# Two transformer blocks with attention, recurrence, retrieved experts and routed experts

A Trainium2 kernel in raw Bass, and a series of changes to it. Each change is traced through the code, then its result is given.

The first block mixes attention, a linear recurrence and a memory branch, then searches product keys and gathers expert rows; the second runs two attention layers, a dense feed-forward and eight routed experts. All engines run from one block with explicit semaphores, and PSUM products rotate through eight banks with `product_ready` counting them and `freed` returning them. In the expert-retrieval loop the pool engine gathers rows into `u_ring` and `v_ring` of eight slots each, the vector engine forms dot products, the scalar engine builds scaled identity matrices in `diag`, and the tensor engine sums rows in PSUM. One `region` of SBUF is laid out again for each phase, so semaphore counts also order one phase's last accesses before the next phase's first writes. The routed experts use counts that advance by a fixed amount per block, whether an expert runs or is skipped.

## The inputs

The reference program's inputs, by name, type and shape:

~~~text
x: float32 [1, 256, 1024]
mem: float32 [1, 256, 1024]
positions: int32 [1, 256]
g_mix: float32 [1, 1024]
g_mem: float32 [1, 1024]
w_in: float32 [1, 1024, 6400]
gate_b: float32 [1, 3072]
attn_sink: float32 [1, 6]
conv_w: float32 [1, 4, 768]
conv_b: float32 [1, 768]
lru_wr: float32 [1, 2, 6, 128, 128]
lru_br: float32 [1, 2, 768]
lru_wi: float32 [1, 2, 6, 128, 128]
lru_bi: float32 [1, 2, 768]
lru_lambda: float32 [1, 2, 768]
w_mem_kv: float32 [1, 1024, 1024]
p_attn: float32 [1, 768, 1024]
p_lru: float32 [1, 768, 1024]
p_mem: float32 [1, 512, 1024]
w_out: float32 [1, 1024, 1024]
g_ffn: float32 [1, 1024]
w_peer_q: float32 [1, 1024, 2048]
peer_sub_keys: float32 [1, 8, 2, 128, 128]
peer_u: float32 [1, 16384, 1024]
peer_v: float32 [1, 16384, 1024]
g_final: float32 [1024]
mem_2: float32 [1, 256, 1024]
positions_2: int32 [1, 256]
w_in_swa_2: float32 [1, 1024, 1408]
attn_sinks_2: float32 [1, 12]
w_in_fox_2: float32 [1, 1024, 2572]
b_forget_2: float32 [1, 12]
w_mem_kv_2: float32 [2, 1024, 512]
w_out_2: float32 [2, 1024, 1024]
ln_attn_g_2: float32 [2, 1024]
ln_attn_b_2: float32 [2, 1024]
w_ffn_in_2: float32 [1, 1024, 5632]
w_ffn_out_2: float32 [1, 2816, 1024]
w_router_2: float32 [1, 1024, 8]
b_router_2: float32 [1, 8]
w_exp_in_2: float32 [1, 8, 1024, 5632]
w_exp_out_2: float32 [1, 8, 2816, 1024]
ln_ffn_g_2: float32 [2, 1024]
ln_ffn_b_2: float32 [2, 1024]
~~~

## The kernel

This version passes the check below. Parts that the changes do not touch are left out, as marked.

~~~python
import math
from contextlib import ExitStack
import numpy as np
import concourse.bass as bass
from concourse import mybir
F32, I32, U32 = mybir.dt.float32, mybir.dt.int32, mybir.dt.uint32
ALU, ACT, AX = mybir.AluOpType, mybir.ActivationFunctionType, mybir.AxisListType
P = 128
S, D = 256, 1024
TILES, KD = S // P, D // P
HALVES = D // 512
EPS, LN_EPS = 1e-6, 1e-5
NEG = -1e30
THETA = 500000.0
AH, AKV, HD = 6, 2, 128
GROUP = AH // AKV
LW, LB = 768, 6
CONV = 4
MH = 4
PH, PK, TOPK = 8, 128, 16
PICKS = PH * TOPK
SH, SKV, MH2, HD2 = 12, 3, 4, 64
FF = 2816
FC = FF // P
NE = 8
ALPHA = 4.0 ** 0.25
SCALE2 = HD2 ** -0.5
C_Q, C_K, C_V, C_XL, C_GL, C_QM, C_G = 0, 6, 8, 10, 16, 22, 26
N_IN = 50
RING, UNIT = 6, KD * 512
BANKS = 8
UV = 8
COLS = {}
# ... lines 34 to 39 left out
N_COLS = _at
CONST = {}
# ... lines 42 to 46 left out
N_CONST = _at
def constants():
    c = np.zeros((P, N_CONST), np.float32)
    def put(name, value):
        at, n = CONST[name]
        c[:, at:at + n] = np.asarray(value, np.float32).reshape(P, n)
# ... lines 53 to 98 left out
HEADS = []
PEER_AT = "peer"
# ... lines 101 to 104 left out
    def transposed(tag):
        for k in range(KD):
            pr((tag, k), "scalar")
    def attention(kinds):
        base = len(heads)
        heads.extend(kinds)
        n = len(kinds)
        for i in range(n + 2):
            if i < n:
                pr(("S", base + i), "vector")
            if 1 <= i <= n:
                pr(("T", base + i - 1), "scalar")
            if i >= 2:
                pr(("V", base + i - 2), "vector")
        return base
# ... lines 120 to 193 left out
def two_blocks(nc, a):
    pl = make_plan()
    ctx = ExitStack()
    sem = lambda name: ctx.enter_context(nc.semaphore(name))
    sb = lambda name, n, dt=F32: ctx.enter_context(nc.sbuf_tensor(name, [P, n], dt))
    def cols_of(w, c0, n):
        return w.rearrange("(k p) n -> p k n", p=P)[:, :, c0:c0 + n]
    def rows_of(w, k0, nk):
        return w.rearrange("(k p) n -> p k n", p=P)[:, k0:k0 + nk, :]
# ... lines 203 to 237 left out
    OUT_ROWS = [3] * 6 + [4]
    e_units = [2] * (FC // 2) + [1] * len(OUT_ROWS)
    N_EU = len(e_units)
# ... lines 241 to 247 left out
    Y0 = PART0 + len(OUT_ROWS) - 1
    SUM0 = Y0 + HALVES
    N_EP = SUM0 + TILES * HALVES
    ring = sb("weight_ring", RING * UNIT)
# ... lines 252 to 254 left out
    C = lambda name: const[:, CONST[name][0]:sum(CONST[name])]
# ... lines 256 to 266 left out
    def cell(n):
        n_small[0] += n
        assert n_small[0] <= 96
        return small[:, n_small[0] - n:n_small[0]]
    REGION = 17920
    region = sb("region", REGION)
    top = [0]
    def area(n, inner=None, dt=None):
        v = region[:, top[0]:top[0] + n]
        top[0] += n
        assert top[0] <= REGION, top[0]
        if dt is not None:
            v = v.bitcast(dt)
        return v if inner is None else v.rearrange("p (a b) -> p a b", b=inner)
    def attention_scratch():
        return [area(512, S) for _ in range(2)], [area(512, S) for _ in range(2)], [area(512, S) for _ in range(2)]
# ... lines 283 to 292 left out
    pos_i = region[:, 6 * S:7 * S].bitcast(I32)
    top[0] = 0
    idx_all = area(TILES * PICKS, PICKS, I32)
    gate_all = area(TILES * PICKS, PICKS)
    stage = area(TILES * TOPK, TOPK, I32)
    u_dot, u_act, pick_w = area(TILES * TOPK, TOPK), area(TILES * TOPK, TOPK), area(TILES * TOPK, TOPK)
    NDIAG = 4
    diag = area(NDIAG * P, P)
    uv_base = top[0]
    u_ring, v_ring = area(UV * D, D), area(UV * D, D)
    top[0] = uv_base
    pq = area(2 * PH * S, S)
    sc = area(TILES * 2 * PH * PK).rearrange("p (t c k) -> p t c k", t=TILES, k=PK)
    sc_less = area(PK)
    top_v, top_u = area(2 * PH * TOPK, TOPK), area(2 * PH * TOPK, TOPK, U32)
    top_f = area(2 * PH * TOPK, TOPK)
    cand, cand_less = area(S), area(S)
    best, best_u = area(PICKS, TOPK), area(PICKS, TOPK, U32)
    half_u, half_f = area(2 * PICKS, PICKS, U32), area(2 * PICKS, PICKS)
    hot = area(PICKS * TOPK).rearrange("p (h k c) -> p h k c", h=PH, c=TOPK)
    key_f = area(2 * PICKS, PICKS)
    idx_f = area(PICKS)
    best_e = area(PICKS, TOPK)
    top[0] = 0
    attention_scratch()
    mem2T = region[:, REGION - KD * S:REGION].rearrange("p (k s) -> p k s", k=KD)
    q2, qm2 = area(SH // 2 * S, S), area(2 * S, S)
    kz = area(SH * S, S)
    kmz = area(MH2 * S, S)
    v2, vm2 = area(TILES * SH * HD2, SH * HD2), area(TILES * MH2 * HD2, MH2 * HD2)
    k_raw = area(2 * S, S)
    f_log, f_cum, f_tmp = area(S), area(S), area(S)
    ffT = region[:, 0:FC * S].rearrange("p (f s) -> p f s", f=FC)
    silu_ff = region[:, FC * S:(FC + 2) * S].rearrange("p (b s) -> p b s", b=2)
    assert (FC + 2) * S <= top[0] <= REGION - KD * S
    top[0] = 0
    pick = area(TILES * P, P)
    pickg = area(TILES * P, P)
    pickT = area(TILES * P, P)
    xeT = area(KD * P, P)
    silu_e = area(2 * 2 * P).rearrange("p (b f s) -> p b f s", b=2, f=2)
    geT = area(FC * P, P)
    ye = area(D)
    logits, r_gate, r_mask, r_slot, r_hot = (area(TILES * NE, NE) for _ in range(5))
# ... lines 337 to 345 left out
    psum = ctx.enter_context(nc.psum_tensor("psum", [P, BANKS, 512], F32))
    weight_in = [sem(f"weight_in{s}") for s in range(RING)]
    product_ready = sem("product_ready")
    freed = {"vector": sem("freed_by_vector"), "scalar": sem("freed_by_scalar")}
    x_in, const_in, mem_in, pos_in, mem2_in = (sem(n) for n in ("x_in", "const_in", "mem_in", "pos_in", "mem2_in"))
    row_in = [sem("row_in0"), sem("row_in1")]
    row_used = sem("row_used")
    vector_step, scalar_step, pool_step = sem("vector_step"), sem("scalar_step"), sem("pool_step")
    square_ready, root_ready, normed = sem("square_ready"), sem("root_ready"), sem("normed")
    angle_ready, table_ready, rope_ready = sem("angle_ready"), sem("table_ready"), sem("rope_ready")
    max_ready, exp_ready, probs_ready = sem("max_ready"), sem("exp_ready"), sem("probs_ready")
    lam_exp, lam_ready, conv_ready = sem("lam_exp"), sem("lam_ready"), sem("conv_ready")
    lru_at, lru_sq_in, lru_sq_out, lru_done = sem("lru_at"), sem("lru_sq_in"), sem("lru_sq_out"), sem("lru_done")
    merged = sem("merged")
    best_ready, best_exp = sem("best_ready"), sem("best_exp")
    search_done, staged, gathers = sem("search_done"), sem("staged"), sem("gathers")
    u_in, v_in = [sem(f"u_in{k}") for k in range(UV)], [sem(f"v_in{k}") for k in range(UV)]
    dots_done, gelu_done, weights_done, diag_done = (sem(n) for n in ("dots_done", "gelu_done", "pick_weights_done", "diag_done"))
    v_used, peer_sum, peer_added = sem("v_used"), sem("peer_sum"), sem("peer_added")
    zeros_ready, forget_exp, forget_e, cum_ready = (sem(n) for n in ("zeros_ready", "forget_exp", "forget_e", "cum_ready"))
    silu_ready, ff_ready, ff_out_used = sem("silu_ready"), sem("ff_ready"), sem("ff_out_used")
    router_exp, router_e, routed, picked = (sem(n) for n in ("router_exp", "router_e", "routed", "picked"))
    e_product = sem("expert_product")
    e_freed = {"vector": sem("expert_freed_by_vector"), "scalar": sem("expert_freed_by_scalar")}
    e_silu, pick_step = sem("expert_silu"), sem("pick_step")
    out_done = sem("out_done")
    rows_order = ["g_mem", "g_mix", "g_ffn", "g_final"]
    for layer in range(2):
# ... lines 374 to 377 left out
    def wait_product(eng, name):
        eng.wait_ge(product_ready, pl.nth[name])
        return psum[:, pl.bank[name], :]
    def wait_freed(eng, name):
        by, n = pl.freed[name]
        eng.wait_ge(freed[by], n)
    def wait_row(eng, i):
        eng.wait_ge(row_in[i % 2], 16 * (i // 2 + 1))
        return rows[:, i % 2, :]
    class Own:
        def __init__(self, eng, s):
            self.eng, self.s, self.n = eng, s, 0
        def __call__(self, ins):
            self.n += 1
            ins.then_inc(self.s, 1)
            self.eng.wait_ge(self.s, self.n)
    E_BANK = {G0: 4, G1: 5, PT: 6}
    for n in range(FC // 2):
        E_BANK[UP0 + n] = n % 4
    E_BANK[Y0], E_BANK[Y0 + 1] = 6, 7
    for n in range(TILES * HALVES):
        E_BANK[SUM0 + n] = 4 + n % 2
    E_BY = {G0: "scalar", G1: "scalar", PT: "scalar", Y0: "scalar", Y0 + 1: "scalar"}
    for j in list(range(UP0, PART0)) + list(range(SUM0, N_EP)):
        E_BY[j] = "vector"
    E_NTH, e_n = {}, {"vector": 0, "scalar": 0}
    for j in sorted(E_BANK):
        e_n[E_BY[j]] += 1
        E_NTH[j] = e_n[E_BY[j]]
    E_PREV = {}
    for j in E_BANK:
# ... lines 409 to 422 left out
    def _(sp):
# ... lines 424 to 437 left out
        def expert_loads(e, b, over):
            for j in range(N_EU):
# ... lines 440 to 442 left out
                else:
                    sp.wait_ge(e_product, b * N_EP + last_use(j - RING + N_EU) + 1)
                if j < FC // 2:
                    w = a["w_exp_in_2"][0][bass.ds(e, 1), :, :].rearrange("e (k p) n -> p (e k) n", p=P)
                    for half in range(2):
                        sp.dma_start(slot(s)[:, half * 8 * S:(half + 1) * 8 * S].rearrange("p (k n) -> p k n", k=KD),
                                     w[:, :, half * FF + S * j:half * FF + S * (j + 1)]).then_inc(weight_in[s], 16)
                else:
                    o = j - FC // 2
                    w = a["w_exp_out_2"][0][bass.ds(e, 1), :, :].rearrange("e (k p) n -> p (e k) n", p=P)
                    sp.dma_start(slot(s)[:, 0:OUT_ROWS[o] * D].rearrange("p (k n) -> p k n", n=D),
                                 w[:, 3 * o:3 * o + OUT_ROWS[o], :]).then_inc(weight_in[s], 16)
        def last_use(j):
            if j < FC // 2:
                return UP0 + j
            return PART0 + j - FC // 2 if j < N_EU - 1 else Y0 + 1
        def skip(b):
            for s in range(RING):
                sp.wait_ge(weight_in[s], b * per_expert[s] + pl.loaded[s])
                sp.sem_inc(weight_in[s], per_expert[s])
        each_expert(sp, expert_loads, skip)
        sp.wait_ge(normed, 8 * TILES)
# ... lines 465 to 467 left out
    def _(pool):
        own = Own(pool, pool_step)
        pool.dma_start(pos_i, a["positions"][0].partition_broadcast(P)).then_inc(pos_in, 16)
        def load_row(i):
            if i >= 2:
                pool.wait_ge(row_used, i - 1)
            name = rows_order[i]
            src = a[name[0]][name[1]] if isinstance(name, tuple) else (a[name] if name == "g_final" else a[name][0])
            pool.dma_start(rows[:, i % 2, :], src.partition_broadcast(P)).then_inc(row_in[i % 2], 16)
        for i in range(4):
            load_row(i)
        pool.wait_ge(search_done, TILES)
        with pool.Fori(0, PH) as h:
            for t in range(TILES):
                it = h * TILES + t
                pool.wait_ge(v_used, it * TOPK + 1)
                pool.tensor_copy(stage[:, t, :], idx_all[:, t, bass.ds(h * TOPK, TOPK)]).then_inc(staged, 1)
                pool.wait_ge(staged, it + 1)
                for k in range(TOPK):
                    if k >= UV:
                        pool.wait_ge(dots_done, it * TOPK + k - UV + 2)
                    else:
                        pool.wait_ge(dots_done, it * TOPK + 1)
                    pool.sem_inc(gathers, 1)
                    pool.indirect_dma_start(u_ring[:, k % UV, :], None, a["peer_u"][0],
                                            bass.IndirectOffsetOnAxis(stage[:, t, k:k + 1], 0)).then_inc(u_in[k % UV], 16)
                for k in range(TOPK):
                    if k >= UV:
                        pool.wait_ge(v_used, it * TOPK + k - UV + 2)
                        pool.sem_inc(gathers, 1)
                    pool.indirect_dma_start(v_ring[:, k % UV, :], None, a["peer_v"][0],
                                            bass.IndirectOffsetOnAxis(stage[:, t, k:k + 1], 0)).then_inc(v_in[k % UV], 16)
        pool.wait_ge(peer_added, 1 + HALVES * TILES * PH)
        pool.dma_start(mem2T[:, :, :], a["mem_2_T"].rearrange("(k p) s -> p k s", p=P)).then_inc(mem2_in, 16)
        pool.dma_start(pos_i, a["positions_2"][0].partition_broadcast(P)).then_inc(pos_in, 16)
        for i in range(4, len(rows_order)):
            load_row(i)
    @block.scalar
    def _(act):
        own = Own(act, scalar_step)
        def give(ins, name):
            ins.then_inc(freed["scalar"], 1)
            assert pl.freed[name] == ("scalar", give.n + 1), name
            give.n += 1
        give.n = 0
# ... lines 513 to 520 left out
        def root():
            n_root[0] += 1
            act.wait_ge(square_ready, n_root[0])
            act.activation(rstd, stat, ACT.Sqrt).then_inc(root_ready, 1)
        def transposed(tag):
            for k in range(KD):
                copy_out((tag, k), actT[:, k, :])
        def rope_tables(i):
            act.wait_ge(angle_ready, 2 * i + 1)
            act.activation(rope_sin, ang, ACT.Sin).then_inc(table_ready, 1)
            act.wait_ge(angle_ready, 2 * i + 2)
            act.activation(rope_cos, turns, ACT.Sin).then_inc(table_ready, 1)
        def attention(base, n):
            for i in range(n + 2):
                if i < n:
                    g = base + i
                    b = g % 2
                    kind, h = heads[g]
                    act.wait_ge(max_ready, g + 1)
                    for t in range(TILES):
                        ins = act.activation(p_buf[b][:, t, :], s_buf[b][:, t, :], ACT.Exp, bias=nmax[:, 2 * b + t:2 * b + t + 1],
                                             accum_out=esum[:, 2 * b + t:2 * b + t + 1])
                    if kind in ("self1", "swa"):
                        sink = col("sink" if kind == "self1" else "sink2", h)
                        ins = act.activation(esink[:, 2 * b:2 * b + 2], nmax[:, 2 * b:2 * b + 2], ACT.Exp, bias=sink)
                    ins.then_inc(exp_ready, 1)
                if 1 <= i <= n:
                    g = base + i - 1
                    copy_out(("T", g), pt_buf[g % 2])
# ... lines 550 to 592 left out
        transposed("h2T")
        for c in range(2 * PH):
            copy_out(("pq", c), pq[:, c, :])
        for t in range(TILES):
            for g in range(4):
                copy_out(("sc", t, g), sc[:, t, 4 * g:4 * g + 4, :])
        for t in range(TILES):
            for h in range(PH):
                n = t * PH + h
                act.wait_ge(best_ready, n + 1)
                act.activation(best_e[:, h, :], best[:, h, :], ACT.Exp, accum_out=esum[:, h % 4:h % 4 + 1]).then_inc(best_exp, 1)
        act.sem_inc(gelu_done, 1)
        act.sem_inc(diag_done, 1)
        with act.Fori(0, PH) as h:
            for t in range(TILES):
                it = h * TILES + t
                act.wait_ge(dots_done, it * TOPK + TOPK + 1)
                act.activation(u_act[:, t, :], u_dot[:, t, :], ACT.Gelu_apprx_tanh).then_inc(gelu_done, 1)
                act.wait_ge(weights_done, it + 1)
                for k in range(TOPK):
                    if k >= NDIAG:
                        act.wait_ge(v_used, it * TOPK + k - NDIAG + 2)
                    else:
                        act.wait_ge(v_used, it * TOPK + 1)
                    act.activation(diag[:, k % NDIAG, :], ident, ACT.Copy, scale=pick_w[:, t, k:k + 1]).then_inc(diag_done, 1)
        root()
        transposed("x2T")
        rope_tables(1)
        for layer in range(2):
            for t in range(TILES):
                copy_out(("vm2", layer, t), vm2[:, t, :])
            nk = SKV if layer == 0 else SH // 2
            for c in range(SH // 2 + nk):
# ... lines 626 to 632 left out
                else:
                    bank = wait_product(act, name)
                    j = 2 * (c - SH // 2)
                    act.wait_ge(zeros_ready, 2)
                    act.activation(kz[0:HD2, j, :], bank[0:HD2, 0:S], ACT.Copy)
                    give(act.activation(kz[HD2:P, j + 1, :], bank[HD2:P, 0:S], ACT.Copy), name)
            for t in range(TILES):
                if layer == 0:
# ... lines 641 to 653 left out
            if layer == 0:
                for f in range(FC):
                    bank = wait_product(act, ("ff", f))
                    if f >= 2:
# ... lines 658 to 664 left out
        def wait_e(j, b):
            act.wait_ge(e_product, b * N_EP + j + 1 + N_EP)
            return psum[:, E_BANK[j], :]
        def expert(e, b, over):
            for j in (G0, G1):
                act.activation(xeT[:, 4 * j:4 * j + 4, :], wait_e(j, b).rearrange("p (k s) -> p k s", k=4), ACT.Copy)\
                   .then_inc(e_freed["scalar"], 1)
            act.activation(pickT[:, :, :], wait_e(PT, b)[:, 0:TILES * P].rearrange("p (t s) -> p t s", t=TILES), ACT.Copy)\
               .then_inc(e_freed["scalar"], 1)
            for n in range(FC // 2):
                bank = wait_e(UP0 + n, b).rearrange("p (f g s) -> p f g s", f=2, g=2)
                act.wait_ge(e_freed["vector"], b * e_n["vector"] + (e_n["vector"] + E_NTH[UP0 + n - 2] if n >= 2
                            else E_NTH[PART0 - 1 - n]))
                act.activation(silu_e[:, n % 2, :, :], bank[:, :, 0, :], ACT.Silu).then_inc(e_silu, 1)
            for h in range(HALVES):
                act.activation(ye[:, 512 * h:512 * h + 512], wait_e(Y0 + h, b), ACT.Copy).then_inc(e_freed["scalar"], 1)
        def skip(b):
            act.wait_ge(e_freed["scalar"], b * e_n["scalar"] + e_n["scalar"])
            act.sem_inc(e_freed["scalar"], e_n["scalar"])
            act.wait_ge(e_silu, b * (FC // 2))
            act.sem_inc(e_silu, FC // 2)
        act.sem_inc(e_freed["scalar"], e_n["scalar"])
        each_expert(act, expert, skip)
        root()
    @block.tensor
    def _(pe):
        def begin(name):
            i = pl.nth[name] - 1
            if i >= BANKS:
                wait_freed(pe, pl.products[i - BANKS])
            return psum[:, pl.bank[name], :]
        def end(ins, name):
            assert pl.nth[name] == end.n + 1, name
            end.n += 1
            ins.then_inc(product_ready, 1)
        end.n = 0
        def unit(name, nk, n, at=0):
            s, count = pl.unit[name]
            pe.wait_ge(weight_in[s], count)
            return slot(s)[:, at:at + nk * n].rearrange("p (k n) -> p k n", k=nk)
# ... lines 705 to 721 left out
        def turn(name, rot, src, after):
            wait_freed(pe, after)
            end(pe.matmul(begin(name)[:, 0:S], C(rot), src, start=True, stop=True), name)
        def attention(base, n, queries, keys, values):
            for i in range(n + 2):
                if i < n:
                    g = base + i
                    kind, h = heads[g]
                    bank = begin(("S", g))
                    for t in range(TILES):
                        fox = kind == "fox"
                        ins = pe.matmul(bank[:, t * S:(t + 1) * S], queries(kind, h)[:, t * P:(t + 1) * P], keys(kind, h),
                                        start=True, stop=not fox)
                        if fox:
                            ins = pe.matmul(bank[:, t * S:(t + 1) * S], ident[0:SH, h:h + 1].to_broadcast([SH, P]), f_cum[0:SH, :],
                                            start=False, stop=True)
                    end(ins, ("S", g))
                if 1 <= i <= n:
                    g = base + i - 1
                    pe.wait_ge(probs_ready, g + 1)
                    bank = begin(("T", g))
                    for k in range(TILES):
                        for t in range(TILES):
                            ins = pe.transpose(bank[:, k * S + t * P:k * S + (t + 1) * P], p_buf[g % 2][:, t, k * P:(k + 1) * P], ident)
                    end(ins, ("T", g))
                if i >= 2:
                    g = base + i - 2
                    bank = begin(("V", g))
                    wait_freed(pe, ("T", g))
                    for k in range(TILES):
                        ins = pe.matmul(bank[:, 0:S], values(*heads[g], k), pt_buf[g % 2][:, k, :], start=(k == 0), stop=(k == TILES - 1))
                    end(ins, ("V", g))
# ... lines 754 to 793 left out
        for t in range(TILES):
            for h in range(HALVES):
                token_major(("out1", t, h), unit(("w_out", h), KD, 512), t, 0, 512, gates)
        transposes("h2T", work, 3)
        wait_freed(pe, ("h2T", KD - 1))
        for c in range(2 * PH):
            feature_major(("pq", c), unit(("peer_q", c // 4), KD, 512), c % 4, actT, KD)
        wait_freed(pe, ("pq", 2 * PH - 1))
        keys = unit("sub_keys", 2 * PH, PK)
        for t in range(TILES):
            for g in range(4):
                bank = begin(("sc", t, g))
                for c in range(4):
                    ins = pe.matmul(bank[:, c * PK:(c + 1) * PK], pq[:, 4 * g + c, t * P:(t + 1) * P], keys[:, 4 * g + c, :],
                                    start=True, stop=True)
                end(ins, ("sc", t, g))
        wait_freed(pe, ("sc", TILES - 1, 3))
        pe.sem_inc(v_used, 1)
        with pe.Fori(0, PH) as h:
            for t in range(TILES):
                it = h * TILES + t
                pe.wait_ge(peer_added, h * TILES * HALVES + 1)
                for k in range(TOPK):
                    pe.wait_ge(diag_done, it * TOPK + k + 2)
                    pe.wait_ge(v_in[k % UV], it * 32 + 16 * (k // UV + 1))
                    for half in range(HALVES):
                        ins = pe.matmul(psum[:, 2 * t + half, :], diag[:, k % NDIAG, :], v_ring[:, k % UV, 512 * half:512 * half + 512],
                                        start=(k == 0), stop=(k == TOPK - 1))
                    ins.then_inc(v_used, 1)
        transposes("x2T", x_tok, 4)
        wait_freed(pe, ("x2T", KD - 1))
        for layer in range(2):
            if layer == 0:
# ... lines 827 to 860 left out
            attention(pl.att2[layer], SH + MH2,
                      lambda kind, h: qm2[:, h // 2, :] if kind == "mem2" else q2[:, h // 2, :],
                      lambda kind, h: {"swa": lambda: kz[:, 2 * (h // 4) + h % 2, :], "fox": lambda: kz[:, h, :],
                                       "mem2": lambda: kmz[:, h, :]}[kind](),
                      lambda kind, h, k: {"swa": lambda: v2[:, k, h // 4 * P:(h // 4 + 1) * P],
# ... lines 866 to 868 left out
            for t in range(TILES):
                for h in range(HALVES):
                    token_major(("out2", layer, t, h), unit(("w_out2", layer, h), KD, 512), t, 0, 512, actT)
            transposes(("aT", layer), x_tok, 5 + 2 * layer)
            wait_freed(pe, (("aT", layer), KD - 1))
            if layer == 0:
                for f in range(FC):
                    w = unit(("ff_in", f // 2), 2 * KD, S)
                    bank = begin(("ff", f))
# ... lines 878 to 881 left out
                    end(ins, ("ff", f))
                pe.wait_ge(ff_ready, FC)
                for t in range(TILES):
                    for h in range(HALVES):
                        begin(("down", t, h))
                f = 0
                for o, n in enumerate(OUT_ROWS):
                    w = unit(("ff_out", o), n, D)
                    for k in range(n):
                        for t in range(TILES):
                            for h in range(HALVES):
                                ins = pe.matmul(psum[:, pl.bank[("down", t, h)], :], ffT[:, f, t * P:(t + 1) * P],
                                                w[:, k, 512 * h:512 * h + 512], start=(f == 0), stop=(f == FC - 1))
                                if f == FC - 1:
                                    end(ins, ("down", t, h))
# ... lines 897 to 912 left out
        def bank_of(j, b):
            i, back = E_PREV[j]
            by = E_BY[i]
            pe.wait_ge(e_freed[by], b * e_n[by] + E_NTH[i] + (0 if back else e_n[by]))
            return psum[:, E_BANK[j], :]
        def expert_unit(j, b):
            s = j % RING
            pe.wait_ge(weight_in[s], b * per_expert[s] + pl.loaded[s] + e_loaded[j])
            return slot(s)
        def expert(e, b, over):
# ... lines 923 to 933 left out
            ins.then_inc(e_product, 1)
            pe.wait_ge(e_freed["scalar"], b * e_n["scalar"] + e_n["scalar"] + E_NTH[G1])
            for n in range(FC // 2):
                bank = bank_of(UP0 + n, b)
# ... lines 938 to 944 left out
            banks = [bank_of(Y0 + h, b) for h in range(HALVES)]
            pe.wait_ge(e_freed["vector"], b * e_n["vector"] + e_n["vector"] + E_NTH[PART0 - 1])
            f = 0
            for o, n in enumerate(OUT_ROWS):
# ... lines 949 to 957 left out
            for t in range(TILES):
                for h in range(HALVES):
                    j = SUM0 + t * HALVES + h
                    bank = bank_of(j, b)
                    pe.wait_ge(e_freed["scalar"], b * e_n["scalar"] + e_n["scalar"] + E_NTH[Y0 + h])
                    pe.matmul(bank, pickT[:, t, :], ye[:, 512 * h:512 * h + 512], start=True, stop=True).then_inc(e_product, 1)
        def skip(b):
            pe.wait_ge(e_product, b * N_EP + N_EP)
            pe.sem_inc(e_product, N_EP)
# ... lines 967 to 969 left out
    def _(dve):
# ... lines 971 to 979 left out
        def tell(ins, s, count, wait=False):
            count[0] += 1
            ins.then_inc(s, 1)
            if wait:
                dve.wait_ge(s, count[0])
# ... lines 985 to 1016 left out
        TURN = 2 * math.pi
# ... lines 1018 to 1020 left out
        ROUND = 1.5 * 2 ** 23
        PI = 3.1415925
        def rope_tables(i):
            dve.wait_ge(pos_in, 16 * (i + 1))
            own(dve.tensor_copy(ang, pos_i))
            own(dve.tensor_scalar(ang, ang, C(("freq1", "freq2")[i]), None, ALU.mult))
            own(dve.tensor_scalar(turns, ang, 1.0 / TURN, ROUND, ALU.mult, ALU.add))
            own(dve.tensor_scalar(turns, turns, ROUND, None, ALU.subtract))
            for part in (T1, T2, T3):
                own(dve.scalar_tensor_tensor(ang, turns, -part, ang, ALU.mult, ALU.add))
            tell(dve.tensor_scalar(ang, ang, PI, -PI, ALU.min, ALU.max), angle_ready, n_angle, True)
            own(dve.scalar_tensor_tensor(turns, ang, -1.0, ang, ALU.mult, ALU.min))
            tell(dve.tensor_scalar(turns, turns, math.pi / 2, None, ALU.add), angle_ready, n_angle)
# ... lines 1034 to 1046 left out
        def attention(base, n, out):
            for i in range(n + 2):
                if i < n:
                    g = base + i
                    b = g % 2
                    kind, h = heads[g]
                    bank = wait_product(dve, ("S", g)).rearrange("p (t s) -> p t s", t=TILES)
                    mask = {"self1": "band", "swa": "chunks", "fox": "causal"}.get(kind)
                    scale = HD ** -0.5 if kind in ("self1", "mem1") else SCALE2
                    if mask:
                        ins = dve.scalar_tensor_tensor(s_buf[b], bank, scale, C(mask).rearrange("p (t s) -> p t s", t=TILES), ALU.mult, ALU.add)
                    else:
                        ins = dve.tensor_scalar(s_buf[b], bank, scale, None, ALU.mult)
                    give(ins, ("S", g), True)
                    m = nmax[:, 2 * b:2 * b + 2]
                    own(dve.tensor_reduce(m, s_buf[b], AX.X, ALU.max))
                    if kind in ("self1", "swa"):
                        ins = dve.tensor_scalar(m, m, col("sink" if kind == "self1" else "sink2", h), -1.0, ALU.max, ALU.mult)
                    else:
                        ins = dve.tensor_scalar(m, m, -1.0, None, ALU.mult)
                    tell(ins, max_ready, n_max)
                if 1 <= i <= n:
                    g = base + i - 1
                    b = g % 2
                    kind, h = heads[g]
                    dve.wait_ge(exp_ready, g + 1)
                    dd, ss = den[:, 2 * b:2 * b + 2], esum[:, 2 * b:2 * b + 2]
                    if kind in ("self1", "swa"):
                        own(dve.tensor_tensor(dd, ss, esink[:, 2 * b:2 * b + 2], ALU.add))
                        ss = dd
                    own(dve.reciprocal(dd, ss))
                    for t in range(TILES):
                        ins = dve.tensor_scalar(p_buf[b][:, t, :], p_buf[b][:, t, :], den[:, 2 * b + t:2 * b + t + 1], None, ALU.mult)
                    tell(ins, probs_ready, n_probs)
                if i >= 2:
                    g = base + i - 2
                    bank = wait_product(dve, ("V", g))
                    p0, p1, dst = out(*heads[g])
                    give(dve.tensor_copy(dst[p0:p1], bank[p0:p1, 0:S]), ("V", g))
# ... lines 1086 to 1129 left out
        for d in range(2):
# ... lines 1131 to 1138 left out
            for b in range(LB):
# ... lines 1140 to 1144 left out
                else:
                    own(dve.tensor_tensor_scan(r[:, ::-1], lru_a[:, b, ::-1], i[:, ::-1], 0.0, ALU.mult, ALU.add))
                    own(dve.tensor_tensor(r, r, xl[:, b, :], ALU.add))
                    own(dve.tensor_tensor(gl[:, b, :], gl[:, b, :], r, ALU.mult))
            dve.sem_inc(lru_done, 1)
        for br in range(3):
            for c in range(KD):
# ... lines 1152 to 1162 left out
        for t in range(TILES):
            for h in range(HALVES):
                bank = wait_product(dve, ("out1", t, h))
                xx = x_tok[:, t, 512 * h:512 * h + 512]
# ... lines 1167 to 1169 left out
        for t in range(TILES):
            for g in range(4):
                wait_freed(dve, ("sc", t, g))
            for c in range(2 * PH):
                v, u = top_v[:, c, :], top_u[:, c, :]
                s = sc[:, t, c, :]
# ... lines 1176 to 1180 left out
            own(dve.tensor_copy(top_f, top_u))
            for h in range(PH):
                grid = cand.rearrange("p (i j) -> p i j", i=TOPK)
                own(dve.tensor_tensor(grid, top_v[:, 2 * h, :].unsqueeze(2).to_broadcast([P, TOPK, TOPK]),
# ... lines 1185 to 1192 left out
                dve.tensor_scalar(v, v, den[:, 0:1], None, ALU.subtract).then_inc(best_ready, 1)
                dve.wait_ge(best_exp, t * PH + h + 1)
                own(dve.reciprocal(den[:, 0:1], esum[:, h % 4:h % 4 + 1]))
                own(dve.tensor_scalar(gate_all[:, t, h * TOPK:(h + 1) * TOPK], best_e[:, h, :], den[:, 0:1], None, ALU.mult))
# ... lines 1197 to 1200 left out
            for half in range(2):
                place = half_f[:, half, :].rearrange("p (h k) -> p h k", h=PH)
                own(dve.tensor_tensor(hot.rearrange("p h k c -> p (h k) c"), half_f[:, half, :].unsqueeze(2).to_broadcast([P, PICKS, TOPK]),
                                      C("iota")[:, 0:TOPK].unsqueeze(1).to_broadcast([P, PICKS, TOPK]), ALU.is_equal))
                keys = top_f.rearrange("p (h x) k -> p h x k", x=2)[:, :, half, :]
                own(dve.tensor_tensor(hot, hot, keys.unsqueeze(2).to_broadcast([P, PH, TOPK, TOPK]), ALU.mult))
                own(dve.tensor_reduce(key_f[:, half, :], hot.rearrange("p h k c -> p (h k) c"), AX.X, ALU.add))
            own(dve.scalar_tensor_tensor(idx_f, key_f[:, 0, :], float(PK), key_f[:, 1, :], ALU.mult, ALU.add))
            dve.tensor_copy(idx_all[:, t, :], idx_f).then_inc(search_done, 1)
            dve.wait_ge(search_done, t + 1)
        dve.sem_inc(dots_done, 1)
        dve.sem_inc(peer_added, 1)
        with dve.Fori(0, PH) as h:
            for t in range(TILES):
                it = h * TILES + t
                for k in range(TOPK):
                    dve.wait_ge(u_in[k % UV], it * 32 + 16 * (k // UV + 1))
                    if k == 0:
                        dve.wait_ge(gelu_done, h * TILES + 1)
                    dve.tensor_tensor_reduce(u_ring[:, k % UV, :], u_ring[:, k % UV, :], work[:, t, :], 1.0, 0.0, ALU.mult, ALU.add,
                                             u_dot[:, t, k:k + 1]).then_inc(dots_done, 1)
                dve.wait_ge(gelu_done, it + 2)
                dve.wait_ge(diag_done, it * TOPK + 1)
                dve.tensor_tensor(pick_w[:, t, :], u_act[:, t, :], gate_all[:, t, bass.ds(h * TOPK, TOPK)], ALU.mult).then_inc(weights_done, 1)
                dve.wait_ge(v_used, it * TOPK + TOPK + 1)
                for half in range(HALVES):
                    xx = x_tok[:, t, 512 * half:512 * half + 512]
                    dve.tensor_tensor(xx, xx, psum[:, 2 * t + half, :], ALU.add).then_inc(peer_added, 1)
                dve.wait_ge(peer_added, it * HALVES + HALVES + 1)
        for t in range(TILES):
            own(dve.tensor_tensor_reduce(work[:, t, :], x_tok[:, t, :], x_tok[:, t, :], 1.0, 0.0, ALU.mult, ALU.add, stat[:, t:t + 1]))
        tell(dve.tensor_scalar(stat, stat, 1.0 / D, EPS, ALU.mult, ALU.add), square_ready, n_square)
        dve.wait_ge(root_ready, n_square[0])
        own(dve.reciprocal(rstd, rstd))
        row = wait_row(dve, n_row[0])
        n_row[0] += 1
        for t in range(TILES):
            tell(dve.scalar_tensor_tensor(x_tok[:, t, :], x_tok[:, t, :], rstd[:, t:t + 1], row, ALU.mult, ALU.mult), normed, n_normed, True)
        dve.sem_inc(row_used, 1)
        own(dve.memset(kz, 0.0))
        dve.memset(kmz, 0.0).then_inc(zeros_ready, 1)
        dve.wait_ge(zeros_ready, 1)
        rope_tables(1)
        for layer in range(2):
            if layer == 1:
                own(dve.memset(kz, 0.0))
                dve.sem_inc(zeros_ready, 1)
            for c in range(2):
                bank = wait_product(dve, ("km2", layer, c))
                own(dve.tensor_copy(kmz[0:HD2, 2 * c, :], bank[0:HD2, 0:S]))
                give(dve.tensor_copy(kmz[HD2:P, 2 * c + 1, :], bank[HD2:P, 0:S]), ("km2", layer, c))
            if layer == 0:
                for c in range(SH // 2 + SKV):
                    if c < SH // 2:
                        rope(("rope2", c), q2[:, c, :], ("in2", 0, c))
                    else:
                        j = 2 * (c - SH // 2)
                        rope(("rope2", c), k_raw[:, c % 2, :], ("in2", 0, c), (kz[:, j, :], kz[:, j + 1, :]))
            else:
                bank = wait_product(dve, ("forget",))
# ... lines 1261 to 1266 left out
                own(dve.tensor_scalar(z, z, 0.0, None, ALU.min))
                own(dve.tensor_tensor(z, z, t, ALU.subtract))
                own(dve.memset(t, 1.0))
                own(dve.tensor_tensor_scan(f_cum[0:SH, :], t, z, 0.0, ALU.mult, ALU.add))
                dve.tensor_scalar(f_cum[0:SH, :], f_cum[0:SH, :], -1.0 / SCALE2, None, ALU.mult).then_inc(cum_ready, 1)
            def out(kind, h):
                c = h // 2 if kind != "mem2" else SH // 2 + h // 2
                return h % 2 * HD2, h % 2 * HD2 + HD2, actT[:, c, :]
            attention(pl.att2[layer], SH + MH2, out)
            for t in range(TILES):
                for h in range(HALVES):
                    bank = wait_product(dve, ("out2", layer, t, h))
                    xx = x_tok[:, t, 512 * h:512 * h + 512]
                    give(dve.scalar_tensor_tensor(xx, xx, ALPHA, bank, ALU.mult, ALU.add), ("out2", layer, t, h), True)
            layer_norm()
            if layer == 0:
                for f in range(FC):
                    dve.wait_ge(silu_ready, f + 1)
                    bank = psum[:, pl.bank[("ff", f)], :]
                    give(dve.tensor_tensor(ffT[:, f, :], silu_ff[:, f % 2, :], bank[:, S:2 * S], ALU.mult), ("ff", f), True)
                    dve.sem_inc(ff_ready, 1)
                for t in range(TILES):
                    for h in range(HALVES):
                        bank = wait_product(dve, ("down", t, h))
                        xx = x_tok[:, t, 512 * h:512 * h + 512]
# ... lines 1292 to 1301 left out
        own(dve.tensor_tensor(r_e, r_top[:, :, 1], r_top[:, :, 0], ALU.subtract))
        dve.sem_inc(router_exp, 1)
        dve.wait_ge(router_e, 1)
        own(dve.tensor_scalar(r_den, r_e, 1.0, None, ALU.add))
        own(dve.reciprocal(r_g[:, :, 0], r_den))
        own(dve.tensor_tensor(r_g[:, :, 1], r_g[:, :, 0], r_e, ALU.mult))
        for t in range(TILES):
# ... lines 1309 to 1312 left out
            own(dve.scalar_tensor_tensor(r_gate[:, t, :], r_hot[:, t, :], r_g[:, t, 1:2], r_gate[:, t, :], ALU.mult, ALU.add))
        dve.sem_inc(router_e, 1)
        bank = wait_product(dve, ("place",))
        places = bank[:, 0:TILES * NE].rearrange("p (t e) -> p t e", t=TILES)
# ... lines 1317 to 1319 left out
        for t in range(TILES):
            own(dve.tensor_scalar(work[:, t, :], x_tok[:, t, :], ALPHA, None, ALU.mult))
        dve.sem_inc(e_freed["vector"], e_n["vector"])
        dve.sem_inc(routed, 1)
        def wait_e(j, b):
            dve.wait_ge(e_product, b * N_EP + j + 1 + N_EP)
            return psum[:, E_BANK[j], :]
        def expert(e, b, over):
# ... lines 1328 to 1332 left out
            else:
                dve.sem_inc(pick_step, 1)
            dve.wait_ge(pick_step, 3 * b + 2)
            dve.tensor_copy(r_den, r_gate[:, :, bass.ds(e, 1)].rearrange("p t e -> p (t e)")).then_inc(pick_step, 1)
# ... lines 1337 to 1340 left out
            ins.then_inc(picked, 1)
            for n in range(FC // 2):
                dve.wait_ge(e_silu, b * (FC // 2) + n + 1)
                bank = psum[:, E_BANK[UP0 + n], :].rearrange("p (f g s) -> p f g s", f=2, g=2)
                dve.tensor_tensor(geT[:, 2 * n:2 * n + 2, :], silu_e[:, n % 2, :, :], bank[:, :, 1, :], ALU.mult)\
                   .then_inc(e_freed["vector"], 1)
            for t in range(TILES):
                for h in range(HALVES):
                    bank = wait_e(SUM0 + t * HALVES + h, b)
                    ww = work[:, t, 512 * h:512 * h + 512]
                    dve.tensor_tensor(ww, ww, bank, ALU.add).then_inc(e_freed["vector"], 1)
        def skip(b):
            dve.sem_inc(pick_step, 3)
            dve.wait_ge(picked, b)
            dve.sem_inc(picked, 1)
            dve.wait_ge(e_freed["vector"], b * e_n["vector"] + e_n["vector"])
            dve.sem_inc(e_freed["vector"], e_n["vector"])
        each_expert(dve, expert, skip)
        dve.wait_ge(e_freed["vector"], (2 * NE + 1) * e_n["vector"])
        for t in range(TILES):
            own(dve.tensor_copy(x_tok[:, t, :], work[:, t, :]))
# ... lines 1362 to 1372 left out
PLAIN = ["x", "mem", "positions", "positions_2", "w_mem_kv", "w_in", "lru_wr", "lru_wi", "p_attn", "p_lru", "p_mem", "w_out",
# ... lines 1374 to 1376 left out
    def by_partition(x):
        return np.ascontiguousarray(x).reshape(-1, P).T
    def on_all(x):
        return np.broadcast_to(x.reshape(1, -1), (P, x.size))
    def chunks(x):
        return x.reshape(KD, P, -1).transpose(1, 0, 2).reshape(P, -1)
# ... lines 1383 to 1399 left out
def kernel(**inputs):
# ... lines 1401 to 1404 left out
    a = {name: nc.dram_tensor("in_" + name, x.shape, mybir.dt.from_np(x.dtype), kind="ExternalInput").ap() for name, x in arrays.items()}
    a["out"] = nc.dram_tensor("out", (1, S, D), F32, kind="ExternalOutput").ap()
# ... lines 1407 to 1410 left out
~~~

## The check

Each version is built for the chip and then run in the instruction-level simulator with its race detector on. The run must end, and the outputs must be finite and agree with the reference within bounds. A version can fail by a data race (a PSUM bank conflict among them), a semaphore race, a deadlock, NaN or inf, wrong values, a read of memory that it has not written, or a refusal by the build. The simulator fills memory that was never written with NaN and refuses most reads of bytes that still belong to an earlier tile.

## Change 1, to the kernel above

~~~diff
--- before.py
+++ after.py
@@ -480,24 +480,23 @@
         with pool.Fori(0, PH) as h:
             for t in range(TILES):
                 it = h * TILES + t
-                pool.wait_ge(v_used, it * TOPK + 1)
+                pool.wait_ge(v_used, it * TOPK)
                 pool.tensor_copy(stage[:, t, :], idx_all[:, t, bass.ds(h * TOPK, TOPK)]).then_inc(staged, 1)
                 pool.wait_ge(staged, it + 1)
                 for k in range(TOPK):
                     if k >= UV:
-                        pool.wait_ge(dots_done, it * TOPK + k - UV + 2)
+                        pool.wait_ge(dots_done, it * TOPK + k - UV + 1)
                     else:
-                        pool.wait_ge(dots_done, it * TOPK + 1)
-                    pool.sem_inc(gathers, 1)
+                        pool.wait_ge(dots_done, it * TOPK)
                     pool.indirect_dma_start(u_ring[:, k % UV, :], None, a["peer_u"][0],
                                             bass.IndirectOffsetOnAxis(stage[:, t, k:k + 1], 0)).then_inc(u_in[k % UV], 16)
                 for k in range(TOPK):
                     if k >= UV:
-                        pool.wait_ge(v_used, it * TOPK + k - UV + 2)
+                        pool.wait_ge(v_used, it * TOPK + k - UV + 1)
                         pool.sem_inc(gathers, 1)
                     pool.indirect_dma_start(v_ring[:, k % UV, :], None, a["peer_v"][0],
                                             bass.IndirectOffsetOnAxis(stage[:, t, k:k + 1], 0)).then_inc(v_in[k % UV], 16)
-        pool.wait_ge(peer_added, 1 + HALVES * TILES * PH)
+        pool.wait_ge(peer_added, 2 * TILES * PH)
         pool.dma_start(mem2T[:, :, :], a["mem_2_T"].rearrange("(k p) s -> p k s", p=P)).then_inc(mem2_in, 16)
         pool.dma_start(pos_i, a["positions_2"][0].partition_broadcast(P)).then_inc(pos_in, 16)
         for i in range(4, len(rows_order)):
@@ -601,19 +600,17 @@
                 n = t * PH + h
                 act.wait_ge(best_ready, n + 1)
                 act.activation(best_e[:, h, :], best[:, h, :], ACT.Exp, accum_out=esum[:, h % 4:h % 4 + 1]).then_inc(best_exp, 1)
-        act.sem_inc(gelu_done, 1)
-        act.sem_inc(diag_done, 1)
         with act.Fori(0, PH) as h:
             for t in range(TILES):
                 it = h * TILES + t
-                act.wait_ge(dots_done, it * TOPK + TOPK + 1)
+                act.wait_ge(dots_done, it * TOPK + TOPK)
                 act.activation(u_act[:, t, :], u_dot[:, t, :], ACT.Gelu_apprx_tanh).then_inc(gelu_done, 1)
                 act.wait_ge(weights_done, it + 1)
                 for k in range(TOPK):
                     if k >= NDIAG:
-                        act.wait_ge(v_used, it * TOPK + k - NDIAG + 2)
+                        act.wait_ge(v_used, it * TOPK + k - NDIAG + 1)
                     else:
-                        act.wait_ge(v_used, it * TOPK + 1)
+                        act.wait_ge(v_used, it * TOPK)
                     act.activation(diag[:, k % NDIAG, :], ident, ACT.Copy, scale=pick_w[:, t, k:k + 1]).then_inc(diag_done, 1)
         root()
         transposed("x2T")
@@ -673,8 +670,8 @@
                .then_inc(e_freed["scalar"], 1)
             for n in range(FC // 2):
                 bank = wait_e(UP0 + n, b).rearrange("p (f g s) -> p f g s", f=2, g=2)
-                act.wait_ge(e_freed["vector"], b * e_n["vector"] + (e_n["vector"] + E_NTH[UP0 + n - 2] if n >= 2
-                            else E_NTH[PART0 - 1 - n]))
+                act.wait_ge(e_freed["vector"], b * e_n["vector"] + e_n["vector"] + n - 1 if n >= 2
+                            else b * e_n["vector"])
                 act.activation(silu_e[:, n % 2, :, :], bank[:, :, 0, :], ACT.Silu).then_inc(e_silu, 1)
             for h in range(HALVES):
                 act.activation(ye[:, 512 * h:512 * h + 512], wait_e(Y0 + h, b), ACT.Copy).then_inc(e_freed["scalar"], 1)
@@ -808,13 +805,12 @@
                                     start=True, stop=True)
                 end(ins, ("sc", t, g))
         wait_freed(pe, ("sc", TILES - 1, 3))
-        pe.sem_inc(v_used, 1)
         with pe.Fori(0, PH) as h:
             for t in range(TILES):
                 it = h * TILES + t
-                pe.wait_ge(peer_added, h * TILES * HALVES + 1)
+                pe.wait_ge(peer_added, h * TILES * HALVES)
                 for k in range(TOPK):
-                    pe.wait_ge(diag_done, it * TOPK + k + 2)
+                    pe.wait_ge(diag_done, it * TOPK + k + 1)
                     pe.wait_ge(v_in[k % UV], it * 32 + 16 * (k // UV + 1))
                     for half in range(HALVES):
                         ins = pe.matmul(psum[:, 2 * t + half, :], diag[:, k % NDIAG, :], v_ring[:, k % UV, 512 * half:512 * half + 512],
@@ -1208,25 +1204,23 @@
             own(dve.scalar_tensor_tensor(idx_f, key_f[:, 0, :], float(PK), key_f[:, 1, :], ALU.mult, ALU.add))
             dve.tensor_copy(idx_all[:, t, :], idx_f).then_inc(search_done, 1)
             dve.wait_ge(search_done, t + 1)
-        dve.sem_inc(dots_done, 1)
-        dve.sem_inc(peer_added, 1)
         with dve.Fori(0, PH) as h:
             for t in range(TILES):
                 it = h * TILES + t
                 for k in range(TOPK):
                     dve.wait_ge(u_in[k % UV], it * 32 + 16 * (k // UV + 1))
                     if k == 0:
-                        dve.wait_ge(gelu_done, h * TILES + 1)
+                        dve.wait_ge(gelu_done, h * TILES)
                     dve.tensor_tensor_reduce(u_ring[:, k % UV, :], u_ring[:, k % UV, :], work[:, t, :], 1.0, 0.0, ALU.mult, ALU.add,
                                              u_dot[:, t, k:k + 1]).then_inc(dots_done, 1)
-                dve.wait_ge(gelu_done, it + 2)
-                dve.wait_ge(diag_done, it * TOPK + 1)
+                dve.wait_ge(gelu_done, it + 1)
+                dve.wait_ge(diag_done, it * TOPK)
                 dve.tensor_tensor(pick_w[:, t, :], u_act[:, t, :], gate_all[:, t, bass.ds(h * TOPK, TOPK)], ALU.mult).then_inc(weights_done, 1)
-                dve.wait_ge(v_used, it * TOPK + TOPK + 1)
+                dve.wait_ge(v_used, it * TOPK + TOPK)
                 for half in range(HALVES):
                     xx = x_tok[:, t, 512 * half:512 * half + 512]
                     dve.tensor_tensor(xx, xx, psum[:, 2 * t + half, :], ALU.add).then_inc(peer_added, 1)
-                dve.wait_ge(peer_added, it * HALVES + HALVES + 1)
+                dve.wait_ge(peer_added, it * HALVES + HALVES)
         for t in range(TILES):
             own(dve.tensor_tensor_reduce(work[:, t, :], x_tok[:, t, :], x_tok[:, t, :], 1.0, 0.0, ALU.mult, ALU.add, stat[:, t:t + 1]))
         tell(dve.tensor_scalar(stat, stat, 1.0 / D, EPS, ALU.mult, ALU.add), square_ready, n_square)
~~~

The change drops the initial increments of `v_used`, `dots_done`, `gelu_done`, `diag_done` and `peer_added`, lowers the matching thresholds by one, removes one `gathers` increment, and rewrites the `e_freed` wait before Silu. Two things are to be checked: whether the first gathers into `u_ring` and `v_ring` follow every access to the search scratch beneath them, and whether each `silu_e` half is read before Silu overwrites it.

`u_ring` covers columns 1152 to 9344 of `region`, over `pq` and `sc`; `v_ring` begins at 9344, over `sc_less` to `best_e`. The tensor engine reads `pq` for the `sc` products, the scalar engine copies those out, and the vector engine passes `wait_freed(dve, ("sc", t, g))` for four g before searching a tile. It passes `dve.wait_ge(best_exp, t * PH + h + 1)` before reading `best_e`. Each search ends, behind operations awaited by `own`, in the copy that increments `search_done`. `pool.wait_ge(search_done, TILES)` needs both copies, so the first gathers follow all these accesses, even with thresholds of 0.

`e_n["vector"]` is 11 + 4 = 15, and `n - 1` equals `E_NTH[UP0 + n - 2]`. For n of 0 or 1 the threshold is only 15b. At b = 0 no expert has read `silu_e`. Later, in expert b - 1 the tensor engine waits for 15b + `E_NTH[PART0 - 1]`, that is 15b + 11, before its sum matmuls; a skipped block reads neither half, and the last expert that ran made the like wait earlier. Counts 10 and 11 are the last reads of the two halves. `wait_e(UP0 + n, b)` needs a product issued after that wait, so both reads precede the Silu writes.

Verdict: it passes the check.

Result: the version passed the check.

## Change 2, on top of change 1

This one passes the check and is taken as given; a later change starts from it.

~~~diff
--- before.py
+++ after.py
@@ -358,7 +358,7 @@
     lru_at, lru_sq_in, lru_sq_out, lru_done = sem("lru_at"), sem("lru_sq_in"), sem("lru_sq_out"), sem("lru_done")
     merged = sem("merged")
     best_ready, best_exp = sem("best_ready"), sem("best_exp")
-    search_done, staged, gathers = sem("search_done"), sem("staged"), sem("gathers")
+    search_done, staged = sem("search_done"), sem("staged")
     u_in, v_in = [sem(f"u_in{k}") for k in range(UV)], [sem(f"v_in{k}") for k in range(UV)]
     dots_done, gelu_done, weights_done, diag_done = (sem(n) for n in ("dots_done", "gelu_done", "pick_weights_done", "diag_done"))
     v_used, peer_sum, peer_added = sem("v_used"), sem("peer_sum"), sem("peer_added")
@@ -493,7 +493,6 @@
                 for k in range(TOPK):
                     if k >= UV:
                         pool.wait_ge(v_used, it * TOPK + k - UV + 1)
-                        pool.sem_inc(gathers, 1)
                     pool.indirect_dma_start(v_ring[:, k % UV, :], None, a["peer_v"][0],
                                             bass.IndirectOffsetOnAxis(stage[:, t, k:k + 1], 0)).then_inc(v_in[k % UV], 16)
         pool.wait_ge(peer_added, 2 * TILES * PH)
@@ -1267,6 +1266,9 @@
                 c = h // 2 if kind != "mem2" else SH // 2 + h // 2
                 return h % 2 * HD2, h % 2 * HD2 + HD2, actT[:, c, :]
             attention(pl.att2[layer], SH + MH2, out)
+            if layer == 0:
+                own(dve.memset(kz, 0.0))
+                dve.sem_inc(zeros_ready, 1)
             for t in range(TILES):
                 for h in range(HALVES):
                     bank = wait_product(dve, ("out2", layer, t, h))
~~~

## Change 3, to the kernel above

~~~diff
--- before.py
+++ after.py
@@ -673,8 +673,8 @@
                .then_inc(e_freed["scalar"], 1)
             for n in range(FC // 2):
                 bank = wait_e(UP0 + n, b).rearrange("p (f g s) -> p f g s", f=2, g=2)
-                act.wait_ge(e_freed["vector"], b * e_n["vector"] + (e_n["vector"] + E_NTH[UP0 + n - 2] if n >= 2
-                            else E_NTH[PART0 - 1 - n]))
+                act.wait_ge(e_freed["vector"], b * e_n["vector"] + e_n["vector"] + n - 1 if n >= 2
+                            else b * e_n["vector"])
                 act.activation(silu_e[:, n % 2, :, :], bank[:, :, 0, :], ACT.Silu).then_inc(e_silu, 1)
             for h in range(HALVES):
                 act.activation(ye[:, 512 * h:512 * h + 512], wait_e(Y0 + h, b), ACT.Copy).then_inc(e_freed["scalar"], 1)
~~~

The change replaces the `e_freed["vector"]` threshold before the expert Silu, using `n - 1` in place of the table lookup for `n >= 2` and `b * e_n["vector"]` for the first two. Two things are to be checked: whether `E_NTH[UP0 + n - 2]` equals `n - 1`, and whether the previous expert's last reads of `silu_e` are ordered before the first two Silu writes.

`E_NTH` numbers the sorted keys of `E_BANK` separately for each releasing engine. `G0`, `G1` and `PT` belong to the scalar engine, so the vector engine's numbers begin at `UP0`: key `UP0 + m` has m + 1 for m from 0 to 10, and four sums bring `e_n["vector"]` to 15. With m = n - 2 the lookup gives n - 1. The conditional binds last in Python, so for n >= 2 the threshold stays 15b + 15 + n - 1.

For n of 0 and 1 the threshold is 15b. At b = 0 no expert has read `silu_e`, and `bank_of` still holds the product for a positive count, which `dve.sem_inc(e_freed["vector"], e_n["vector"])` supplies. Later, half 0 was last read for n = 10 and half 1 for n = 9, at totals 15b + 11 and 15b + 10. In expert b - 1 the tensor engine waits for 15b + 11 before its sum matmuls; a skipped block does not read `silu_e`, and the last expert that ran made the like wait earlier. The Trainium skill's page "TensorE: Matmul & The Clock Gate" says matmuls complete in program order, so `wait_e(UP0 + n, b)` passes after both reads.

Verdict: it passes the check.

Result: the version passed the check.

## Change 4, on top of change 2

~~~diff
--- before.py
+++ after.py
@@ -1235,9 +1235,6 @@
         dve.wait_ge(zeros_ready, 1)
         rope_tables(1)
         for layer in range(2):
-            if layer == 1:
-                own(dve.memset(kz, 0.0))
-                dve.sem_inc(zeros_ready, 1)
             for c in range(2):
                 bank = wait_product(dve, ("km2", layer, c))
                 own(dve.tensor_copy(kmz[0:HD2, 2 * c, :], bank[0:HD2, 0:S]))
~~~

The change removes the `kz` memset and `zeros_ready` increment at the start of layer 1, leaving the ones after the layer 0 attention. Two things are to be checked: whether the halves of `kz` that layer 1 does not write still hold zeros after `ffT` and `silu_ff` have been used, and whether `zeros_ready` reaches 2 before the scalar engine writes `kz`.

From `top[0] = 0`, `attention_scratch()` takes 3072 columns, `q2` 1536 and `qm2` 512, so `kz` covers 5120 to 8192 in slots of 256. `ffT` covers 0 to 5632 and `silu_ff` 5632 to 6144. Hence `ffT` rows 20 and 21 lie on `kz` slots 0 and 1, and the two `silu_ff` buffers on slots 2 and 3. The remaining memset runs after the layer 0 attention, and the layer 0 feed-forward then fills those 1024 columns with products and Silu values. In layer 1 the scalar engine writes, of `kz`, only `kz[0:HD2, j, :]` and `kz[HD2:P, j + 1, :]` for even j. The other 64 partitions of slots 0 to 3 keep feed-forward data.

`zeros_ready` gets one increment from the `kmz` memset and one after the attention, so `act.wait_ge(zeros_ready, 2)` passes and nothing stalls.

The "fox" scores use `kz[:, h, :]` against `q2[:, h // 2, :]` over all 128 partitions. Heads 0 to 3 therefore add the neighbouring head's query times leftover data where zeros belong, and their scores are wrong.

Verdict: it gives wrong values.

Result: the version gave wrong values.

~~~text
output 0 (1, 256, 1024): relative error 3.366e-02 (under 2e-2 is asked for); farthest at (0, 171, 798): -1.302247166633606 for -0.8132861256599426
~~~

## Change 5, on top of change 1

~~~diff
--- before.py
+++ after.py
@@ -488,6 +488,7 @@
                         pool.wait_ge(dots_done, it * TOPK + k - UV + 1)
                     else:
                         pool.wait_ge(dots_done, it * TOPK)
+                    pool.sem_inc(gathers, 1)
                     pool.indirect_dma_start(u_ring[:, k % UV, :], None, a["peer_u"][0],
                                             bass.IndirectOffsetOnAxis(stage[:, t, k:k + 1], 0)).then_inc(u_in[k % UV], 16)
                 for k in range(TOPK):
@@ -670,8 +671,8 @@
                .then_inc(e_freed["scalar"], 1)
             for n in range(FC // 2):
                 bank = wait_e(UP0 + n, b).rearrange("p (f g s) -> p f g s", f=2, g=2)
-                act.wait_ge(e_freed["vector"], b * e_n["vector"] + e_n["vector"] + n - 1 if n >= 2
-                            else b * e_n["vector"])
+                act.wait_ge(e_freed["vector"], b * e_n["vector"] + (e_n["vector"] + E_NTH[UP0 + n - 2] if n >= 2
+                            else E_NTH[PART0 - 1 - n]))
                 act.activation(silu_e[:, n % 2, :, :], bank[:, :, 0, :], ACT.Silu).then_inc(e_silu, 1)
             for h in range(HALVES):
                 act.activation(ye[:, 512 * h:512 * h + 512], wait_e(Y0 + h, b), ACT.Copy).then_inc(e_freed["scalar"], 1)
~~~

The change restores the `gathers` increment before each `u_ring` gather and the `E_NTH` lookups in the `e_freed["vector"]` wait before the expert Silu. Two things are to be checked: whether the thresholds for the first two Silu writes are always reached and cover the last reads of `silu_e`, and whether each `u_ring` gather follows the dot product that last read its slot.

`e_freed["vector"]` starts at 15 from `dve.sem_inc(e_freed["vector"], e_n["vector"])`, and every block adds 15: eleven multiplies that read `silu_e` and four adds, or the whole 15 in `skip`. `E_NTH[PART0 - 1]` is 11 and `E_NTH[PART0 - 2]` is 10. At b = 0 the starting 15 satisfies both. Afterwards 15b + 11 marks the multiply for n = 10 of block b - 1, which read half 0, and 15b + 10 marks n = 9, which read half 1. Those multiplies wait on `e_silu` of their own block, which the scalar engine issued earlier, so the thresholds are reached. For n >= 2 the count names the multiply of n - 2, on the same half.

Sixteen gathers per iteration share eight `u_ring` slots. For k >= 8 the threshold 16 * `it` + k - 7 is the completion of dot k - 8, the slot's last reader. For k < 8, 16 * `it` includes dot k + 8 of the preceding iteration. `pool.sem_inc(gathers, 1)` stands between wait and gather and lowers neither threshold, so each gather still follows its reader.

Verdict: it passes the check.

Result: the version passed the check.

## Change 6, to the kernel above

~~~diff
--- before.py
+++ after.py
@@ -480,7 +480,7 @@
         with pool.Fori(0, PH) as h:
             for t in range(TILES):
                 it = h * TILES + t
-                pool.wait_ge(v_used, it * TOPK + 1)
+                pool.wait_ge(v_used, it * TOPK)
                 pool.tensor_copy(stage[:, t, :], idx_all[:, t, bass.ds(h * TOPK, TOPK)]).then_inc(staged, 1)
                 pool.wait_ge(staged, it + 1)
                 for k in range(TOPK):
~~~

The change lowers by one the `v_used` threshold on which the pool engine waits before it copies indices into `stage`. Two things are to be checked: whether the gathers into the first eight `v_ring` slots stay ordered after the previous iteration's last matmul, and whether the copy into `stage` stays ordered after the gathers that read its earlier indices.

`v_used` starts at 1 through `pe.sem_inc(v_used, 1)` and rises by 16 per iteration. The threshold `it * TOPK` is thus met once matmul k = 14 of iteration `it` - 1 is done, which leaves out k = 15, the last reader of slot 7. Before any `v_ring` gather the pool engine passes the `u_ring` loop, whose last wait is `dots_done` at 16 * `it` + 9. With the initial increment of `dots_done`, that means eight dots of iteration `it`. The vector engine starts those dots only after `dve.wait_ge(v_used, it * TOPK + TOPK + 1)` of iteration `it` - 1, which needs all sixteen matmuls. All eight first slots are therefore free; at `it` = 0 no matmul has read `v_ring`, and `pool.wait_ge(search_done, TILES)` already stands before the loop.

`stage[:, t, :]` was last used by the gathers of iteration `it` - 2. Their matmuls finish at a `v_used` of 16 * `it` - 15, below the threshold, and each matmul waited for its `v_in`. The matmuls also need `diag_done`, which follows the scalar engine's wait for all sixteen dots, each behind its `u_in`. Every gather that read those indices has completed before the copy overwrites them.

Verdict: it passes the check.

Result: the version passed the check.
